# A change to a kernel

A Trainium2 kernel in Tile. Each change is traced through the code before it is run; then its result is given, and at the end why.

## The inputs

From the reference program:

~~~python
D_MODEL = 1024
BATCH = 1
SEQ = 1024
DEPTH = 1
RET_HEADS = 4
RET_QK_DIM = 128
RET_V_DIM = 256
RET_CHUNK = 128
RET_QK_W = RET_HEADS * RET_QK_DIM
RET_V_W = RET_HEADS * RET_V_DIM
NA_HEADS = 8
NA_HEAD_DIM = 64
NA_W = NA_HEADS * NA_HEAD_DIM
GRID_W = 64
NA_WIN_ROWS = 8
NA_WIN_COLS = 16
NA_Q_BLOCK_COLS = 16
NA_K_BLOCK_COLS = 32
NA_REL_ROWS = 2 * NA_WIN_ROWS - 1
NA_REL_COLS = 2 * NA_WIN_COLS - 1
D_FF = 2816
RMS_EPS = 1e-6
ROPE_BASE = 10000.0
NEG_INF = -1e30
MIX_SPLITS = (RET_QK_W, RET_QK_W, RET_V_W, RET_V_W, NA_W, NA_W, NA_W, D_MODEL, D_MODEL)
MIX_IN_W = sum(MIX_SPLITS)
kernel_name = "hybrid_retention_natten_macaron_block"
_drawn_inputs = setup_inputs
def setup_inputs(seed: int = 0) -> dict:
    key = jax.random.key(seed)
    ks = jax.random.split(key, 20)
    f32 = jnp.float32
    def w(k, shape, fan_in):
        return jax.random.normal(k, (DEPTH,) + shape, f32) * (fan_in ** -0.5)
    def gain(k):
        return 1.0 + 0.05 * jax.random.normal(k, (DEPTH, D_MODEL), f32)
    gamma0 = 1.0 - 2.0 ** (-5.0 - np.arange(RET_HEADS, dtype=np.float32))
    logit0 = jnp.asarray(np.log(gamma0 / (1.0 - gamma0)), f32)
    return {
        "x": jax.random.normal(ks[0], (BATCH, SEQ, D_MODEL), f32),
        "ffn1_pre_norm": gain(ks[1]),
        "ffn1_w_in": w(ks[2], (D_MODEL, 2 * D_FF), D_MODEL),
        "ffn1_w_out": w(ks[3], (D_FF, D_MODEL), D_FF),
        "ffn1_post_norm": gain(ks[4]),
        "mix_pre_norm": gain(ks[5]),
        "w_mix_in": w(ks[6], (D_MODEL, MIX_IN_W), D_MODEL),
        "ret_decay_fwd": logit0[None] + 0.1 * jax.random.normal(ks[7], (DEPTH, RET_HEADS), f32),
        "ret_decay_bwd": logit0[None] + 0.1 * jax.random.normal(ks[8], (DEPTH, RET_HEADS), f32),
        "na_rel_bias": 0.02 * jax.random.normal(ks[9], (DEPTH, NA_HEADS, NA_REL_ROWS, NA_REL_COLS), f32),
        "w_ret_out": w(ks[10], (RET_V_W, D_MODEL), RET_V_W),
        "w_na_out": w(ks[11], (NA_W, D_MODEL), NA_W),
        "w_mix_out": w(ks[12], (D_MODEL, D_MODEL), D_MODEL),
        "mix_post_norm": gain(ks[13]),
        "ffn2_pre_norm": gain(ks[14]),
        "ffn2_w_in": w(ks[15], (D_MODEL, 2 * D_FF), D_MODEL),
        "ffn2_w_out": w(ks[16], (D_FF, D_MODEL), D_FF),
        "ffn2_post_norm": gain(ks[17]),
    }
def setup_inputs(seed=0):
    import zlib
    import numpy as np
    out = dict(_drawn_inputs(seed))
    spreads = {}
    factors = {'na_rel_bias': 8.0, 'ffn2_post_norm': 3.635}
    for name, (base, spread) in spreads.items():
        noise = np.random.default_rng([zlib.crc32(name.encode()), seed]).standard_normal(out[name].shape)
        drawn = base * np.exp(spread * noise) if base else spread * noise
        out[name] = __import__('jax').numpy.asarray(drawn.astype(out[name].dtype))
    for name, factor in factors.items():
        out[name] = (out[name] * factor).astype(out[name].dtype)
    return out
~~~

## The kernel

This version passes the check below. Parts that the changes do not touch are left out, as marked.

~~~python
from contextlib import ExitStack
import numpy as np
import concourse.bass as bass
import concourse.tile as tile
from concourse import mybir
from concourse.masks import make_identity
from concourse._compat import with_exitstack
F32 = mybir.dt.float32
F32R = mybir.dt.float32r
AF = mybir.ActivationFunctionType
ALU = mybir.AluOpType
AX = mybir.AxisListType
PSUM = bass.MemoryType.PSUM
DRAM = bass.MemoryType.DRAM
P = 128
D = 1024
S = 1024
KT = D // P
TT = S // P
DFF = 2816
FT = DFF // P
EPS = 1e-6
RH = 4
NHP = 4
# ... lines 25 to 31 stand in the diff
class Core:
    def __init__(self, tc, const, wpool, psum, dram):
        self.tc, self.nc = tc, tc.nc
        self.const, self.wpool, self.psum, self.dram = const, wpool, psum, dram
        nc = self.nc
        self.ident = const.tile([P, P], F32, name="ident")
        make_identity(nc, self.ident)
        self.mhalf = const.tile([P, 8], F32, name="mhalf")
        nc.gpsimd.memset(self.mhalf, -0.5)
        self.small = None
    def split(self, h, l, src, scale=None, eng=None):
        nc = self.nc
        hf = h.bitcast(F32)
        if scale is None:
            nc.scalar.copy(h, src)
            (eng or nc.vector).tensor_tensor(l, src, hf, ALU.subtract)
        else:
            nc.scalar.activation(h, src, AF.Copy, scale=scale)
            nc.vector.scalar_tensor_tensor(l, src, scale, hf, op0=ALU.mult, op1=ALU.subtract)
    def store(self, dst, src):
        self.nc.gpsimd.dma_start(dst, src)
    def raw(self, src, n=D):
        raw = self.wpool.tile([P, D], F32, tag="wraw", name="wraw", bufs=3)
        self.nc.sync.dma_start(raw[:, :n], src)
        return raw
    def piece(self, src, eng=None):
        h = self.wpool.tile([P, 512], F32R, tag="wh", name="wh", bufs=8)
        l = self.wpool.tile([P, 512], F32R, tag="wl", name="wl", bufs=8)
        self.split(h, l, src, eng=eng)
        return h, l
# ... lines 62 to 72 stand in the diff
        r = self.small.tile([P, 8], F32, tag="rstd", name="rstd", bufs=4)
        self.nc.gpsimd.tensor_tensor(r[:, :n], ms, self.mhalf[:, :n], ALU.pow)
        return r
    def norm_T(self, x, gain, t, pool, put, ss=None):
        nc = self.nc
        xn = pool.tile([P, D], F32, tag="tmp", name="tmp", bufs=3)
        if ss is None:
# ... lines 80 to 83 left out
        with self.tc.high_priority(offset=100):
            nc.vector.tensor_scalar(ss[:, 2:3], ss[:, 0:1], ss[:, 1:2], EPS, ALU.add, ALU.add)
# ... lines 86 to 90 left out
    def flip(self, halves, t, put, tag="pt", bufs=2):
# ... lines 92 to 101 left out
    def out_proj(self, nk, lhs, wload, done, groups=((0, 1, 2), (3, 4, 5), (6, 7)), tail=3, lag=8, space=3):
# ... lines 103 to 113 left out
        for toks in groups:
            banks = {t: [self.bank() for _ in range(2)] for t in toks}
# ... lines 116 to 121 left out
            for t in toks:
                for k, a, w in last:
                    one(t, k, a, w)
                f = done(t, banks[t])
                if f is not None:
                    left.append([max(lag, max([e[0] for e in left], default=-space) + space), f])
        return [f for _, f in left]
class Filler:
    def __init__(self, gen):
        self.gen, self.marks = gen, set()
    def step(self):
        m = next(self.gen, "end")
        if m == "end":
            return False
# ... lines 136 to 142 stand in the diff
    def until(self, mark):
        while mark not in self.marks:
            assert self.step()
    def drain(self):
        while self.step():
            pass
class Ep:
    def __init__(self, c, pool, post, pre, half, resid, dst, put):
        self.c, self.pool, self.half, self.resid, self.dst, self.put = c, pool, half, resid, dst, put
        nc = c.nc
        self.post = pool.tile([P, D], F32, tag="gpost", name="gpost", bufs=1)
        nc.sync.dma_start(self.post, post)
        self.pre = None
        if pre is not None:
            self.pre = pool.tile([P, D], F32, tag="gpre", name="gpre", bufs=1)
            nc.sync.dma_start(self.pre, pre)
    def __call__(self, t, banks):
        c, nc = self.c, self.c.nc
        y = self.pool.tile([P, D], F32, tag="tmp", name="tmp", bufs=3)
        x = self.pool.tile([P, D], F32, tag="epx", name="epx", bufs=2)
        nc.sync.dma_start(x, self.resid(t))
        ss = c.small.tile([P, 3], F32, tag="ss3", name="ss3", bufs=6)
        f = 4.0 if self.half else 1.0
        for b in range(2):
            nc.scalar.activation(y[:, b * 512:(b + 1) * 512], banks[b], AF.Square,
                                 scale=(1.0 / 16.0 if self.half else 1.0 / 32.0), accum_out=ss[:, b:b + 1])
        nc.vector.tensor_scalar(ss[:, 2:3], ss[:, 0:1], ss[:, 1:2], f * EPS, ALU.add, ALU.add)
        r = c.rstd(ss[:, 2:3], 1)
        sx = c.small.tile([P, 3], F32, tag="ss3", name="ss3", bufs=6)
        for b in range(2):
            bs = slice(b * 512, (b + 1) * 512)
            nc.vector.scalar_tensor_tensor(y[:, bs], banks[b], r[:, 0:1], self.post[:, bs],
                                           op0=ALU.mult, op1=ALU.mult)
            (nc.gpsimd if t > 5 else nc.vector).tensor_tensor(x[:, bs], y[:, bs], x[:, bs], ALU.add)
            if self.pre is not None:
                nc.scalar.activation(y[:, bs], x[:, bs], AF.Square, scale=1.0 / 32.0, accum_out=sx[:, b:b + 1])
        (nc.sync.dma_start if self.pre is None else c.store)(self.dst(t), x)
        if self.pre is not None:
            return c.norm_T(x, self.pre, t, self.pool, self.put, sx)
class Winograd:
    NAMES = ("a11", "a12", "a22", "s1", "s2", "s3", "s4")
    def __init__(self, c, pools, tmp, bufs, spill=None):
        self.c, self.tmp, self.spill, self.s3_on_pool = c, tmp, spill, ()
        self.pools, self.bufs, self.ops = dict(zip(self.NAMES, (pools[i] for i in (0, 0, 1, 2, 2, 2, 2)))), bufs, {}
# ... lines 187 to 193 left out
    def put(self, t, g, pt):
# ... lines 195 to 203 left out
        if g == 0:
# ... lines 205 to 208 left out
            eng = nc.gpsimd if t in self.s3_on_pool else nc.vector
            eng.tensor_tensor(self.s3, h1, self.a21, ALU.subtract)
            eng.tensor_tensor(self.s3, self.s3, l1, ALU.add)
            return
        a21, s3 = self.a21, self.s3
        s1 = a21 if self.spill is None else tmp()
        c.split(*self.part("a22", ts), pt)
        nc.vector.tensor_tensor(s1, pt, a21, ALU.add)
        c.split(*self.part("s3", ts), s3)
        nc.vector.tensor_tensor(s3, pt, s3, ALU.subtract)
        c.split(*self.part("s1", ts), s1)
        c.split(*self.part("s2", ts), s3)
        nc.gpsimd.tensor_tensor(s3, h2, s3, ALU.subtract)
        nc.gpsimd.tensor_tensor(s3, s3, l2, ALU.add)
        return lambda: c.split(*self.part("s4", ts), s3, eng=nc.gpsimd)
def xslice(xop):
    def f(k, h):
        s = slice(h * 512, (h + 1) * 512)
# ... lines 227 to 242 stand in the diff
            g = self.c.raw(self.srcs[i][0])
            self.begun[i] = []
            for j, a in enumerate(("a11", "a12")):
                self.begun[i].append(self.c.bank())
                b = self.c.piece(g[:, j * 512:(j + 1) * 512])
                ah, al = self.x.op(a)
                for k in range(4):
                    self.c.mm3(self.begun[i][j], [p[:, k * P:(k + 1) * P] for p in b], (ah[:, k], al[:, k]),
                               k == 0, k == 3)
                    yield
    def lead(self, save=None, between=(), on_pool=()):
        n = self.held + self.saved
        for i in (*range(self.held, n), *range(self.held)):
            if i in self.begun:
                continue
            g = self.c.raw(self.srcs[i][0])
            eng = self.c.nc.gpsimd if i in on_pool else None
            ps = [self.product("a11", g[:, :512], eng), self.product("a12", g[:, 512:], eng)]
            if between:
                f = between.pop(0)()
                if f is not None:
                    between.append(f)
            if i >= self.held:
                sb = [save(), save()]
                for a, b in zip(sb, ps):
                    for p, s in self.pieces(a):
                        self.c.nc.scalar.copy(p, b[:, s])
                ps = sb
            self.begun[i] = ps
    @staticmethod
    def pieces(a):
        a = a if isinstance(a, list) else [a]
        n = 512 // len(a)
        return [(p, slice(j * n, (j + 1) * n)) for j, p in enumerate(a)]
    def behind(self, e):
# ... lines 278 to 284 stand in the diff
        b11, b21, b12, b22 = g[:, :512], g[:, 512:], u[:, :512], u[:, 512:]
        t1, t3, t4 = b11, b12, b21
        t2 = c.wpool.tile([P, 512], F32, tag="t2", name="t2", bufs=1)
        p1 = self.begun[i][0] if i in self.begun else self.product("a11", b11)
        c11 = out(0)
        for p, s in self.pieces(p1):
            nc.scalar.copy(c11[:, s], p)
        self.behind(tt(t1, b12, b11, ALU.subtract))
        tt(t2, b22, t1, ALU.subtract)
# ... lines 294 to 303 stand in the diff
        self.last = tt(c21, p7, c12, ALU.add).ins
        p5 = self.product("s1", t1)
        c22 = out(3)
        tt(c22, p5, c21, ALU.add)
        tt(c12, p5, c12, ALU.add)
        done(3)
        tt(t4, b21, t2, ALU.subtract)
        p4 = self.product("a22", t4)
        tt(c21, p4, c21, ALU.add)
        done(1)
        p3 = self.product("s4", b22)
        tt(c12, p3, c12, ALU.add)
        done(2)
def ffn_in(c, pairs, pool, put):
    nc = c.nc
    for i in range(FT):
# ... lines 320 to 332 stand in the diff
        self.c, self.tmp, self.dst = c, tmp, dst
    def __call__(self, i, gt):
        c, eng, j = self.c, self.c.nc.gpsimd, i // 2
        if i % 2 == 0:
            self.a11, self.a21 = gt[:, 512:], gt[:, :512]
            return
        a11, a21, a12, a22 = self.a11, self.a21, gt[:, 512:], gt[:, :512]
        s = [self.tmp.tile([P, 4, P], F32, tag="cmb", name="cmb", bufs=4).rearrange("p k t -> p (k t)")
             for _ in range(4)]
        for o, a, b, op in ((0, a21, a22, ALU.add), (2, a11, a21, ALU.subtract), (1, a22, s[2], ALU.subtract),
                            (3, a12, s[1], ALU.subtract)):
# ... lines 344 to 349 stand in the diff
    def __call__(self, src):
        p = self.pools[self.n % len(self.pools)]
        self.n += 1
        r = p.tile([P, 512], F32, tag="graw", name="graw", bufs=self.raws[p is not self.pools[0]])
        self.c.nc.sync.dma_start(r, src)
        a = [p.tile([P, 512], F32R, tag=g, name=g, bufs=self.pools.count(p)) for g in ("gh", "gl")]
        self.c.split(*a, r)
        return a
class Epilogue:
    def __init__(self, c, pool, post, pre, resid, dst, put):
        self.c, self.resid, self.dst, self.put = c, resid, dst, put
        self.src = post, pre
        self.post, self.pre = (None if g is None else pool.tile([P, D], F32, name=f"gain{i}")
                               for i, g in enumerate(self.src))
        ss = [c.small.tile([P, 6], F32, tag="ss4", name="ss4", bufs=TT) for _ in range(TT)]
        self.ss = [(s[:, :3], s[:, 3:]) for s in ss]
    def gains(self):
        for g, src in zip((self.post, self.pre), self.src):
            if g is not None:
                self.c.nc.sync.dma_start(g, src)
    def square(self, t, b, h, junk, out=None, eng=None):
        c = self.c
        c.nc.scalar.activation(junk, h, AF.Square, scale=1.0 / 16.0, accum_out=self.ss[t][0][:, b:b + 1])
        (eng or c.nc.gpsimd).tensor_tensor(h if out is None else out, h, self.post[:, b * 512:(b + 1) * 512], ALU.mult)
    def steps(self, t, x, halves):
        c, nc = self.c, self.c.nc
        ss, sx = self.ss[t]
        nc.vector.tensor_scalar(ss[:, 2:3], ss[:, 0:1], ss[:, 1:2], 4.0 * EPS, ALU.add, ALU.add)
        r = c.rstd(ss[:, 2:3], 1)
        yield
        for b, h in enumerate(halves):
            bs = slice(b * 512, (b + 1) * 512)
            nc.vector.scalar_tensor_tensor(x[:, bs], h, r[:, 0:1], x[:, bs], op0=ALU.mult, op1=ALU.add)
            nc.sync.dma_start(self.dst(t)[:, bs], x[:, bs])
            if self.pre is not None:
                nc.scalar.activation(h, x[:, bs], AF.Square, scale=1.0 / 32.0, accum_out=sx[:, b:b + 1])
        yield
        if self.pre is None:
            return
        nc.vector.tensor_scalar(sx[:, 2:3], sx[:, 0:1], sx[:, 1:2], EPS, ALU.add, ALU.add)
        r = c.rstd(sx[:, 2:3], 1)
        for b, h in enumerate(halves):
# ... lines 392 to 432 stand in the diff
        tt(q[1][:, u], b, q[0][:, u], ALU.add)
    def p5(u, b):
        nc.scalar.copy(q[2][:, u], b)
    def p7(u, b):
        tt(q[3][:, u], b, q[1][:, u], ALU.add)
        def more():
            xload(u)
            add(q[1][:, u], q[1][:, u], q[2][:, u], ALU.add)
            add(q[2][:, u], q[3][:, u], q[2][:, u], ALU.add)
            ep.square(u, 1, q[2][:, u], spare[u])
        later.extend((more, None))
    def p4(u, b):
        tt(q[3][:, u], b, q[3][:, u], ALU.add)
        ep.square(u, 0, q[3][:, u], b)
        later.extend(stages(u, (q[3][:, u], q[2][:, u])))
    def stages(t, halves):
        g = ep.steps(t, xs[t], halves)
        f = []
        return [lambda: next(g), lambda: next(g)] + [
            lambda: f.append(next(g)), lambda: f[0](*(("ps", 6) if i < 6 else ("pt", 2)))] * (ep.pre is not None)
    def p2(u, b):
        tt(q[0][:, u], b, q[0][:, u], ALU.add)
        ep.square(4 + u, 0, q[0][:, u], b)
    def p3(u, b):
        e = tt(q[1][:, u], b, q[1][:, u], ALU.add)
        out = q[1][:, u] if ep.pre is not None else q[3][:, u]
        ep.square(4 + u, 1, q[1][:, u], b if ep.pre is not None else spare[2 + u % 2], out, nc.vector if u == 3 else nc.gpsimd)
        g = ep.steps(4 + u, xs[4 + u], (q[0][:, u], out))
        next(g)
        rest.append(g)
        if u > 0:
            with c.tc.issue_after(e.ins):
                next(rest[u - 1])
        if u == 3:
            next(g)
        if ep.pre is not None:
# ... lines 469 to 506 stand in the diff
            side[n]()
        if n in xloads:
            xload(xloads[n])
        if later and i > 3:
# ... lines 511 to 513 left out
        if k == 0:
            banks = {u: c.bank() if i % 2 == 0 or u < 2 else c.bank("pt", 2) for u in range(4)}
        ab = operands.pop(n)
        if i == len(products) - 1 and k >= NK - 4:
            last.append((k, *ab))
        else:
            for u in range(4):
                one(u, k, *ab)
        if k == NK - 1:
            operand(n + 2)
# ... lines 524 to 530 stand in the diff
    def lhs(k, toks):
        n = len(toks) * P
        p0 = toks[0] * P
        raw = pool.tile([P, 384], F32, tag="graw", name="graw", bufs=2)
        h = pool.tile([P, 384], F32R, tag="gh", name="gh", bufs=3)
        l = pool.tile([P, 384], F32R, tag="gl", name="gl", bufs=3)
        c.nc.sync.dma_start(raw[:, :n], src(k)[:, p0:p0 + n])
        c.split(h[:, :n], l[:, :n], raw[:, :n])
        return {t: (h[:, j * P:(j + 1) * P], l[:, j * P:(j + 1) * P]) for j, t in enumerate(toks)}
    return lhs
def na_cores(c, pool, d, bias, fill, n0, n1, n2, side={}):
    nc = c.nc
    kop, qraw, qop, vop, ots, bts = {}, {}, {}, {}, {}, {}
    def qload(hp):
        qraw[hp] = [pool.tile([P, S], F32, tag="qraw", name="qraw", bufs=2) for _ in range(2)]
# ... lines 546 to 554 left out
    def load(hp):
        kr = pool.tile([P, S], F32, tag="kraw", name="kraw", bufs=1)
        nc.sync.dma_start(kr, d["nk"][hp])
        kop[hp] = [pool.tile([P, S], F32R, tag=f"k{e}", name=f"k{e}", bufs=2) for e in range(2)]
        for e in range(2):
            es, es_ = slice(64 * e, 64 * e + 64), slice(64 - 64 * e, 128 - 64 * e)
            for b in range(2):
                bs = slice(b * 512, b * 512 + 512)
                c.split(kop[hp][e][es, bs], kop[hp][e][es_, bs], kr[es, bs], eng=nc.gpsimd if hp and b else None)
# ... lines 564 to 625 left out
    for i in range(n + 2):
# ... lines 627 to 640 left out
        if 1 <= i <= n:
            hp, _, _, cb = units[i - 1]
# ... lines 643 to 645 left out
        if i >= 2:
            hp, _, rg, cb = units[i - 2]
# ... lines 648 to 651 left out
class Decays:
    def __init__(self, c, pool, logits, tabs):
        nc = c.nc
        t = pool.tile([P, 8, 6], F32, name="dect")
        x = pool.tile([P, 8], F32, name="decx")
        nc.sync.dma_start(x, logits)
        a, e, z, w, s, lg = (t[:, :, i] for i in range(6))
        nc.vector.tensor_scalar(a, x, -1.0, None, ALU.mult)
        nc.vector.tensor_tensor(a, a, x, ALU.min)
        nc.scalar.activation(e, a, AF.Exp)
        nc.vector.tensor_scalar(w, e, 2.0, None, ALU.add)
        nc.vector.reciprocal(w, w)
        nc.vector.tensor_tensor(z, e, w, ALU.mult)
        nc.vector.tensor_tensor(w, z, z, ALU.mult)
        nc.vector.memset(s, 1.0 / 17.0)
        for n in (15, 13, 11, 9, 7, 5, 3, 1):
            nc.vector.tensor_tensor(s, s, w, ALU.mult)
            nc.vector.tensor_scalar(s, s, 1.0 / n, None, ALU.add)
        nc.vector.tensor_tensor(s, s, z, ALU.mult)
        nc.vector.tensor_scalar(lg, x, 0.0, None, ALU.min)
        nc.vector.scalar_tensor_tensor(lg, s, -2.0, lg, op0=ALU.mult, op1=ALU.add)
        self.lg = lg
        tb = pool.tile([P, 4], F32, name="dectb")
        nc.sync.dma_start(tb, tabs[:, 256:260])
        df = pool.tile([P, 2, P], F32, name="decd")
        nc.sync.dma_start(df.rearrange("p a b -> p (a b)"), tabs[:, :256])
        self.qd = pool.tile([P, 2, RH], F32, name="decq")
        self.kd = pool.tile([P, 2, RH], F32, name="deck")
        self.gc = pool.tile([P, 2, RH], F32, name="decg")
        self.dm = pool.tile([P, RH, P], F32, name="decm")
        for b in range(2):
            ls = lg[:, 4 * b:4 * b + 4]
            nc.vector.tensor_scalar(self.qd[:, b], ls, tb[:, b:b + 1], None, ALU.mult)
            nc.vector.tensor_scalar(self.kd[:, b], ls, tb[:, 2 + b:3 + b], None, ALU.mult)
            nc.vector.tensor_scalar(self.gc[:, b], ls, 128.0, None, ALU.mult)
        for h in range(RH):
            nc.vector.tensor_scalar(self.dm[:, h], df[:, 0], lg[:, h:h + 1], None, ALU.mult)
            nc.vector.scalar_tensor_tensor(self.dm[:, h], df[:, 1], lg[:, 4 + h:5 + h], self.dm[:, h],
                                           op0=ALU.mult, op1=ALU.add)
        for q in (self.qd, self.kd, self.gc, self.dm):
            nc.scalar.activation(q, q, AF.Exp)
        for q in (self.kd, self.dm):
            nc.vector.tensor_scalar(q, q, RET_SCALE, None, ALU.mult)
# ... lines 695 to 699 left out
def ret_cores(c, pool, spool, d, dec, fill, n):
    nc = c.nc
    NC = TT
    def load(h):
        raw = {}
        for q in "kq":
            raw[q] = pool.tile([P, S], F32, tag=f"{q}raw", name=f"{q}raw", bufs=1)
            nc.sync.dma_start(raw[q], d[f"r{q}"][h])
        return raw
# ... lines 709 to 736 left out
    def update(h, b, kd, cc, v, old, new):
        up = c.bank()[:, :256]
# ... lines 739 to 772 left out
    def store(h, cc, yn):
        cs = slice(cc * P, (cc + 1) * P)
        rg = spool.tile([P, 2, P], F32, tag="rg", name="rg", bufs=2)
        nc.sync.dma_start(rg, d["rg"][2 * h:2 * h + 2, :, cs].rearrange("k p t -> p k t"))
        pt = c.bank("pt", 2)
        for j in range(2):
            nc.tensor.transpose(pt[:, j * P:(j + 1) * P], yn[:, j * P:(j + 1) * P], c.ident)
        nc.vector.tensor_tensor(rg, pt[:, :256].rearrange("p (k t) -> p k t", k=2), rg, ALU.mult)
        c.store(d["ry"][2 * h:2 * h + 2, :, cs].rearrange("k p t -> p k t"), rg)
    left = []
    raw = load(0)
# ... lines 784 to 786 left out
    for h in range(RH):
# ... lines 788 to 801 left out
        raw = load(h + 1) if h + 1 < RH else None
# ... lines 803 to 835 left out
    for e in left:
        fill(n[8])
        store(*e)
@with_exitstack
def trunk_layer(ctx: ExitStack, tc, x, g1a, w1i, w1o, g1b, gma, wmt, wnv, wrv, logits, dtab, rope, bias,
                wro, wno, wmo, gmb, g2a, w2i, w2o, g2b, out):
    nc = tc.nc
    const = ctx.enter_context(tc.tile_pool(name="const", bufs=1))
    wpool = ctx.enter_context(tc.tile_pool(name="w", bufs=1))
    psum = ctx.enter_context(tc.tile_pool(name="psum", bufs=1, space=PSUM))
    dram = ctx.enter_context(tc.tile_pool(name="dram", bufs=1, space=DRAM))
    edge = ctx.enter_context(tc.tile_pool(name="edge", bufs=1, side="right"))
    c = Core(tc, const, wpool, psum, dram)
    c.small = const
    edge.tile([P, 120], F32, name="edge")
    const.tile([P, 8], F32, name="pad")
# ... lines 852 to 857 stand in the diff
        "nq": dt("nq", [NHP, P, S]), "nk": dt("nk", [NHP, P, S]), "nv": dt("nv", [16, 64, 512]), "nvg": dt("nvg", [4, 4, P, 512]),
        "no": dt("no", [NHP, P, S]), "rq": dt("rq", [RH, P, S]), "rk": dt("rk", [RH, P, S]),
        "rv": dt("rv", [TT, P, D]), "rg": dt("rg", [8, P, S]), "ry": dt("ry", [8, P, S]),
        "sr": dt("sr", [8, P, S]), "sn": dt("sn", [8, P, S]), "z": dt("z", [8, P, S]), "m": dt("m", [8, P, S]),
# ... lines 862 to 865 left out
    def pool(stack, name, side="left"):
        return stack.enter_context(tc.tile_pool(name=name, bufs=1, side=side))
# ... lines 868 to 870 left out
    with tc.tile_pool(name="norm1", bufs=1) as ep:
        g = ep.tile([P, D], F32, tag="gpre", name="gpre", bufs=1)
        nc.sync.dma_start(g, g1a)
        for t in range(TT):
            xt = ep.tile([P, D], F32, tag="epx", name="epx", bufs=3)
            nc.sync.dma_start(xt, x[t * P:(t + 1) * P, :])
            f = c.norm_T(xt, g, t, ep, wx.put)()
            if f is not None:
                f()
        fin = Pairs(c, wx, [(w1i[i], w1i[FT + i]) for i in LeftFactors.order], 3, 3)
# ... lines 881 to 886 stand in the diff
    x0pool = pool(right, "x0", "right")
    x1_stack = ExitStack()
    x1pool = pool(x1_stack, "x1", "right")
    wx = Winograd(c, (x0pool, x1pool, spool), None, (4, 4, 2, 8, 8, 8, 8), d["a21"])
# ... lines 891 to 902 stand in the diff
    a21 = []
    def xh(t, k):
        return a21 if (t, k) == (1, 0) else wx.op(("a11", "a12", None, "a22")[2 * t + k])
    def vproj(src, groups, done):
        for toks in groups:
            banks = {t: c.bank() for t in toks}
            for k in range(KT):
                if k % 2 == 0:
                    w = ahead.pop(k // 2) if k // 2 in ahead else c.load_w(src[k // 2])
                for t in toks:
                    tt = slice((t % 4) * P, (t % 4 + 1) * P)
                    c.mm3(banks[t], [q[:, k % 4, tt] for q in xh(t // 4, k // 4)], w[k % 2], k == 0, k == KT - 1)
                    yield
            for t in toks:
                done(t, banks[t])
# ... lines 918 to 925 left out
        def f(t, b):
            e = ev()
            nc.scalar.copy(e[:, :512], b)
            c.store(d["rv"][t][:, j * 512:(j + 1) * 512], e[:, :512])
# ... lines 930 to 936 left out
    def first():
# ... lines 938 to 949 left out
    with tc.tile_pool(name="pa", bufs=1) as pa:
        evpool[:] = [pa]
        fill.drain()
# ... lines 953 to 959 left out
        for i, (_, _, f, g, fn) in enumerate(jobs):
# ... lines 961 to 964 left out
            def done(j):
                h = j % 2
                if fn == "rotary":
                    rotate(turners[j], half(), parts[j], *tabs[h])
                elif fn is not None:
                    nc.scalar.activation(parts[j], parts[j], fn)
                c.store((f, g)[j // 2][:, h * 512:(h + 1) * 512], parts[j])
            mx.run(i, part, done)
            if i == 2:
                x1pool = pool(x1_stack, "x1b", "right")
                a21[:] = [x1pool.tile([P, 4, 512], F32R, name=f"a21{q}") for q in "hl"]
                for k in range(2):
                    raw = c.raw(d["a21"][:, 2 * k:2 * k + 2].rearrange("p k t -> p (k t)"))
# ... lines 978 to 989 left out
    def gate(i, dst, halves=(0, 1)):
# ... lines 991 to 1002 left out
    def products():
# ... lines 1004 to 1015 left out
        for i in range(4, 8):
            raw = c.raw(d["no"][i - 4])
# ... lines 1018 to 1034 left out
    with tc.tile_pool(name="na", bufs=1) as na:
# ... lines 1036 to 1038 left out
    with tc.tile_pool(name="ret", bufs=1) as ret:
# ... lines 1040 to 1044 left out
    fill.drain()
# ... lines 1046 to 1050 left out
    for k in range(KT):
        raw = c.raw(d["ry"][k])
        c.split(yop[0][k // 4][:, k % 4], yop[1][k // 4][:, k % 4], raw)
    for i0 in (0, 3, 6):
        tiles = range(i0, min(i0 + 3, 8))
        m, z, w, banks = {}, {}, {}, {}
# ... lines 1057 to 1069 left out
        for i in tiles:
            for k in range(KT if i0 > 0 else 0):
                one(i, k)
            for h in range(2):
                hs = slice(h * 512, (h + 1) * 512)
                nc.vector.tensor_tensor(m[i][:, hs], banks[i][h], m[i][:, hs], ALU.mult)
                nc.vector.tensor_tensor(m[i][:, hs], m[i][:, hs], z[i][:, hs], ALU.add)
            c.store(d["m"][i], m[i])
# ... lines 1078 to 1084 left out
    with tc.tile_pool(name="ep2", bufs=1) as ep:
        rest = c.out_proj(KT, stream(c, gs, lambda k: d["m"][k]), lambda k: c.load_w(wmo[k]),
                          Ep(c, ep, gmb, g2a, False, rows(x1), rows(x2), wx.put))
        fin = Pairs(c, wx, [(w2i[i], w2i[FT + i]) for i in LeftFactors.order], 3, 1)
        def save():
            return [gs.tile([P, 384], F32, tag=n, name=n, bufs=3)[:, :256] for n in ("gh", "gl")]
        fin.lead(save, rest)
# ... lines 1092 to 1107 stand in the diff
    f = np.float32
    i = np.arange(P)
    dtab = np.zeros((P, 260), f)
    dtab[:, :P] = np.maximum(i[None, :] - i[:, None], 0)
    dtab[:, P:256] = np.maximum(i[:, None] - i[None, :], 0)
    dtab[:, 256], dtab[:, 257], dtab[:, 258], dtab[:, 259] = i + 1, P - i, P - 1 - i, i
    inv = (f(1.0) / (f(10000.0) ** np.linspace(0.0, 1.0, 64, dtype=f))).astype(f)
    ang = (np.arange(S, dtype=f)[:, None] * inv[None, :]).astype(f).T
    cos, sin = np.cos(ang).astype(f), np.sin(ang).astype(f)
    rope = np.stack([np.concatenate([cos, cos]), np.concatenate([sin, -sin])], axis=1)
    return dtab, np.ascontiguousarray(rope)
def _bias_tiles(rel):
    out = np.empty((4, 6, P, 2, 384), np.float32)
    q = np.arange(P)
    k = np.arange(384)
    for rg in range(2):
        for v, cb in enumerate((0, 1, 3)):
            qr, qc = (8 * rg + q // 16)[:, None], (16 * cb + q % 16)[:, None]
            kr, kc = (4 * rg + k // 32)[None], (KEY_OFF[cb] + k % 32)[None]
            rs, ws = np.clip(qr - 4, 0, 8), np.clip(qc - 8, 0, 48)
            ok = (kr >= rs) & (kr < rs + 8) & (kc >= ws) & (kc < ws + 16)
            ri, ci = np.clip(kr - qr + 7, 0, 14), np.clip(kc - qc + 15, 0, 30)
            t = np.where(ok[None], rel[:, ri, ci], np.float32(-1e30))
            out[:, rg * 3 + v] = t.reshape(4, 2, P, 384).transpose(0, 2, 1, 3)
    return out
def _tiles_T(w, k):
# ... lines 1134 to 1140 stand in the diff
    a = {n: np.asarray(v)[0] for n, v in inputs.items()}
    def gain(n):
        return np.ascontiguousarray(np.broadcast_to(a[n][None], (P, D)))
    wm = a["w_mix_in"]
    wt = np.concatenate([wm[:, 0:1024], wm[:, 2048:4096], wm[:, 4608:6656]], axis=1)
    dtab, rope = _consts()
    logits = np.concatenate([a["ret_decay_fwd"], a["ret_decay_bwd"]])
    wno = _tiles_T(a["w_na_out"], 4).reshape(4, 2, P, 512).transpose(0, 2, 1, 3).reshape(4, P, D)
    arrays = [
        a["x"], gain("ffn1_pre_norm"), _tiles_T(a["ffn1_w_in"], KT), _quads(a["ffn1_w_out"]),
        gain("ffn1_post_norm"), gain("mix_pre_norm"), _tiles_T(wt, KT),
        wm[:, 4096:4608].reshape(4, 2, P, 512).transpose(0, 2, 1, 3).reshape(4, P, D),
        wm[:, 1024:2048].reshape(4, 2, P, 2, 512).transpose(3, 0, 2, 1, 4).reshape(2, 4, P, D), np.broadcast_to(logits[None], (P, 8)), dtab, rope,
        _bias_tiles(a["na_rel_bias"]), _tiles_T(a["w_ret_out"], KT), wno, a["w_mix_out"].reshape(KT, P, D),
# ... lines 1155 to 1161 stand in the diff
        feeds[f"in_{i}_dram"] = v
        args.append(nc.dram_tensor(f"in_{i}_dram", v.shape, mybir.dt.from_np(v.dtype), kind="ExternalInput").ap())
    args.append(nc.dram_tensor("out_0_dram", (S, D), F32, kind="ExternalOutput").ap())
    with tile.TileContext(nc) as tc:
        trunk_layer(tc, *args)
    r = _run(nc, [feeds], core_ids=[0])
    return r.results[0]["out_0_dram"].reshape(1, S, D)
~~~

## The check

Each version is built for the chip and then run in the instruction-level simulator with its race detector on. The run must end, and the outputs must be finite and agree with the reference within bounds. A version can fail by a data race, a semaphore race, a deadlock, NaN or inf, wrong values, a read of memory that it has not written, or a refusal by the build. The simulator fills memory that was never written with NaN and refuses most reads of bytes that still belong to an earlier tile. Tile gives a tile its slot at its first write; tiles of one tag take their slots in the order in which the code first writes them, while other ready work may be reordered; a deadlock over slots is found when the kernel is built.

## Change 1, to the kernel above

~~~diff
--- before.py
+++ after.py
@@ -25,7 +25,6 @@
 NA_FILL = (12, 2, 2)
 RET_FILL = (14, 2, 2, 4, 2, 3, 0, 1, 2)
 FLIP_FILL = (8, 8, 8, 8, 2)
-LOADS = (0, 2, 4, 6, 9, 12, 14, 17, 20, 23, 26, 29)
 NA_UNITS = ((0, 0, 0), (3, 1, 0), (1, 0, 1), (1, 0, 2), (4, 1, 1), (4, 1, 2), (2, 0, 3), (5, 1, 3))
 KEY_OFF = (0, 8, 24, 32)
 RET_SCALE = 128 ** -0.5
@@ -62,11 +61,11 @@
     def load_w(self, src):
         raw = self.raw(src)
         return [self.piece(raw[:, b * 512:(b + 1) * 512]) for b in range(2)]
-    def mm3(self, ps, a, b, start, stop):
+    def mm3(self, ps, a, b, start, stop, more=False):
         mm = self.nc.tensor.matmul
-        mm(ps, a[0], b[0], start=start, stop=False)
-        mm(ps, a[0], b[1], start=False, stop=False)
-        mm(ps, a[1], b[0], start=False, stop=stop)
+        mm(ps, a[0], b[0], start=start, stop=False, skip_group_check=more)
+        mm(ps, a[0], b[1], start=False, stop=False, skip_group_check=more)
+        mm(ps, a[1], b[0], start=False, stop=stop, skip_group_check=more)
     def bank(self, tag="ps", bufs=6):
         return self.psum.tile([P, 512], F32, tag=tag, name=tag, bufs=bufs)
     def rstd(self, ms, n):
@@ -136,7 +135,7 @@
         if m is not None:
             self.marks.add(m)
         return True
-    def __call__(self, n):
+    def __call__(self, n=1):
         for _ in range(n):
             if not self.step():
                 return
@@ -227,16 +226,19 @@
         return xop[0][k // 4][:, k % 4, s], xop[1][k // 4][:, k % 4, s]
     return f
 class Pairs:
-    def __init__(self, c, x, srcs, held, saved=0):
-        self.c, self.x, self.srcs, self.held, self.saved = c, x, srcs, held, saved
+    def __init__(self, c, x, srcs, held, saved=0, side=None):
+        self.c, self.x, self.srcs, self.held, self.saved, self.side = c, x, srcs, held, saved, side
         self.begun = {}
         self.last = None
-    def product(self, a, b, eng=None):
-        bank = self.c.bank()
+    def product(self, a, b, eng=None, onto=None):
+        bank = self.c.bank() if onto is None else onto
         ah, al = self.x.op(a)
         b = self.c.piece(b, eng)
         for k in range(4):
-            self.c.mm3(bank, [p[:, k * P:(k + 1) * P] for p in b], (ah[:, k], al[:, k]), k == 0, k == 3)
+            self.c.mm3(bank, [p[:, k * P:(k + 1) * P] for p in b], (ah[:, k], al[:, k]),
+                       onto is None and k == 0, k == 3, onto is not None)
+        if self.side is not None:
+            self.side()
         return bank
     def leads(self):
         for i in range(self.held):
@@ -278,7 +280,7 @@
         if self.last is not None:
             self.c.tc.add_manual_dep(e.ins, self.last.name, mybir.DependencyInfo(
                 mybir.DependencyClass.NoSync, mybir.DependencyReason.DATA), reason="order")
-    def run(self, i, out, done):
+    def run(self, i, out, done, chain=False):
         c, nc = self.c, self.c.nc
         tt = nc.vector.tensor_tensor
         g, u = (c.raw(a) for a in self.srcs[i])
@@ -294,10 +296,13 @@
         p6 = self.product("s2", t2)
         c12 = out(2)
         tt(c12, p6, c11, ALU.add)
-        p2 = self.begun[i][1] if i in self.begun else self.product("a12", b21)
-        for p, s in self.pieces(p2):
-            tt(c11[:, s], p, c11[:, s], ALU.add)
-        done(0)
+        if chain and i not in self.begun:
+            done(0, self.product("a12", b21, onto=p1))
+        else:
+            p2 = self.begun[i][1] if i in self.begun else self.product("a12", b21)
+            for p, s in self.pieces(p2):
+                tt(c11[:, s], p, c11[:, s], ALU.add)
+            done(0)
         self.behind(tt(t3, b22, b12, ALU.subtract))
         p7 = self.product("s3", t3)
         c21 = out(1)
@@ -320,13 +325,15 @@
         gate = [pool.tile([P, 512], F32, tag=f"c{j}", name=f"c{j}", bufs=2) for j in range(2)]
         gt = pool.tile([P, S], F32, tag="gt", name="gt", bufs=3)
         up = gt[:, :512], gt[:, 512:]
-        def done(j):
+        def done(j, src=None):
             if j < 2:
-                nc.scalar.activation(gate[j], gate[j], AF.Silu)
+                nc.scalar.activation(gate[j], gate[j] if src is None else src, AF.Silu)
             if j in (1, 2):
                 nc.vector.tensor_tensor(up[j % 2], gate[j % 2], up[j % 2], ALU.mult)
-        pairs.run(i, (*gate, *up).__getitem__, done)
+        pairs.run(i, (*gate, *up).__getitem__, done, True)
         put(i, gt)
+    pairs.side.drain()
+    pairs.side = None
 class LeftFactors:
     order = [j + h * FT // 2 for j in range(FT // 2) for h in range(2)]
     def __init__(self, c, tmp, dst):
@@ -344,6 +351,33 @@
             eng.tensor_tensor(s[o], a, b, op)
         for n, a in zip(Winograd.NAMES, (a11, a12, a22, *s)):
             c.store(self.dst[n][:, j * 512:(j + 1) * 512], a)
+def right_factors(c, pool, w_out, dst, first):
+    nc = c.nc
+    tt = nc.vector.tensor_tensor
+    for _ in range(first):
+        yield
+    for k in range(FT // 2):
+        g, u = (pool.tile([P, D], F32, tag="wq", name="wq", bufs=2) for _ in range(2))
+        t2 = pool.tile([P, 512], F32, tag="wt", name="wt", bufs=1)
+        nc.sync.dma_start(g, w_out[k, 0])
+        nc.sync.dma_start(u, w_out[k, 1])
+        b11, b21, b12, b22 = g[:, :512], g[:, 512:], u[:, :512], u[:, 512:]
+        yield
+        yield
+        yield
+        tt(b11, b12, b11, ALU.subtract)
+        c.store(dst["s1"][:, k * 512:(k + 1) * 512], b11)
+        yield
+        tt(t2, b22, b11, ALU.subtract)
+        c.store(dst["s2"][:, k * 512:(k + 1) * 512], t2)
+        yield
+        tt(b12, b22, b12, ALU.subtract)
+        c.store(dst["s3"][:, k * 512:(k + 1) * 512], b12)
+        yield
+        tt(b21, b21, t2, ALU.subtract)
+        c.store(dst["a22"][:, k * 512:(k + 1) * 512], b21)
+        yield
+        yield
 class Blocks:
     def __init__(self, c, pools, raws):
         self.c, self.pools, self.raws, self.n = c, pools, raws, 0
@@ -392,41 +426,17 @@
             bs = slice(b * 512, (b + 1) * 512)
             nc.vector.scalar_tensor_tensor(h, x[:, bs], r[:, 0:1], self.pre[:, bs], op0=ALU.mult, op1=ALU.mult)
         yield lambda *a: c.flip(halves, t, self.put, *a)
-def ffn_out(c, tiles, q, blocks, w_out, gl, ep, side={}):
+def ffn_out(c, xtiles, spare, q, blocks, w_out, fac, gl, ep, side={}):
     nc = c.nc
     NK = FT // 2
     tt, add = nc.vector.tensor_tensor, nc.gpsimd.tensor_tensor
-    spare = [t[2][:, 3] for b in tiles for t in b]
     later, rest, flips, xs = [], [], [], {}
-    def quad(k, i, j):
-        return tiles[i][j][k // 4][:, k % 4]
-    def load(i, j, n):
-        m = min(4, NK - 4 * n)
-        nc.sync.dma_start(tiles[i][j][n][:, :m], w_out[2 * i + j][:, n * 2048:n * 2048 + m * 512]
-                          .rearrange("p (k f) -> p k f", k=m))
     def xload(t):
-        if t < 4 or ep.pre is None:
-            tile = (tiles[0][1] + tiles[0][0])[t // 2]
-            xs[t] = tile[:, t % 2 * 2:t % 2 * 2 + 2].rearrange("p k f -> p (k f)")
-            nc.sync.dma_start(xs[t], ep.resid(t))
+        if t // 2 < len(xtiles):
+            xs[t] = xtiles[t // 2][:, t % 2 * 2:t % 2 * 2 + 2].rearrange("p k f -> p (k f)")
         else:
-            xs[t] = c.raw(ep.resid(t))
-    order = []
-    def sub(out, a, b):
-        e = nc.gpsimd.tensor_tensor(out, a, b, ALU.subtract).ins
-        if order:
-            c.tc.add_manual_dep(e, order[-1].name, mybir.DependencyInfo(
-                mybir.DependencyClass.NoSync, mybir.DependencyReason.DATA), reason="order")
-        order.append(e)
-    def t1(k):
-        sub(quad(k, 0, 0), quad(k, 0, 1), quad(k, 0, 0))
-    def t2(k):
-        sub(spare[k % 4], quad(k, 1, 1), quad(k, 0, 0))
-    def t3(k):
-        sub(quad(k, 0, 1), quad(k, 1, 1), quad(k, 0, 1))
-    def t4(k):
-        t2(k)
-        sub(quad(k, 0, 0), quad(k, 1, 0), spare[k % 4])
+            xs[t] = c.wpool.tile([P, D], F32, tag="wraw", name="wraw", bufs=3)
+        nc.sync.dma_start(xs[t], ep.resid(t))
     def p1(u, b):
         nc.scalar.copy(q[0][:, u], b)
     def p6(u, b):
@@ -469,38 +479,33 @@
             flips.extend(next(rest[j]) for j in ((), (), (0,), (1, 2, 3))[u])
         if u == 2 and 7 not in xs:
             xload(7)
-    def b11(k):
-        if k < 4:
-            if k % 2 == 0:
-                raws.append(c.raw(w_out[0][:, k * 512:(k + 2) * 512]))
-            return raws[-1][:, k % 2 * 512:k % 2 * 512 + 512]
-        return quad(k, 0, 0)
-    raws = []
-    products = (("a11", b11, p1), ("s1", lambda k: quad(k, 0, 0), p5),
-                ("s2", lambda k: spare[k % 4], p6), ("s3", lambda k: quad(k, 0, 1), p7),
-                ("a22", lambda k: quad(k, 0, 0), p4), ("a12", lambda k: quad(k, 1, 0), p2),
-                ("s4", lambda k: quad(k, 1, 1), p3))
+    raws, quads = {}, {"a11": (0, 0), "a12": (1, 0), "s4": (1, 1)}
+    def raw(n, k):
+        if k % 2 == 0:
+            m = min(2, NK - k)
+            raws[n] = c.wpool.tile([P, D], F32, tag="wraw", name="wraw", bufs=3)
+            if n in quads:
+                i, j = quads[n]
+                nc.sync.dma_start(raws[n][:, :m * 512].rearrange("p (k f) -> p k f", k=m),
+                                  w_out[k:k + m, j, :, i * 512:(i + 1) * 512].rearrange("k p f -> p k f"))
+            else:
+                nc.sync.dma_start(raws[n][:, :m * 512], fac[n][:, k * 512:(k + m) * 512])
+        return c.piece(raws[n][:, k % 2 * 512:k % 2 * 512 + 512])
+    products = (("a11", p1), ("s1", p5), ("s2", p6), ("s3", p7), ("a22", p4), ("a12", p2), ("s4", p3))
     steps = [(i, k) for i in range(len(products)) for k in range(NK)]
-    loads = dict(zip(LOADS, ((0, 0, 1), (0, 0, 2), (0, 0, 0),
-                             *((i, j, n) for i, j in ((0, 1), (1, 1), (1, 0)) for n in range(3)))))
     xloads = {n: 4 + j for j, n in enumerate((68, 69, 70) if ep.pre is not None else (59, 62, 65, 68))}
     operands, banks, last = {}, {}, []
-    def prepare(n):
-        for f, n0 in zip((t1, t2, t3, t4), (8, 19, 24, 30)):
-            if 0 <= n - n0 < NK:
-                f(n - n0)
     def operand(n):
         if n < len(steps) and n not in operands:
             i, k = steps[n]
-            operands[n] = blocks(gl[products[i][0]][:, k * 512:(k + 1) * 512]), c.piece(products[i][1](k))
+            name = products[i][0]
+            g = blocks(gl[name][:, k * 512:(k + 1) * 512])
+            operands[n] = g, raw(name, k)
     def one(u, k, a, b):
         c.mm3(banks[u], [p[:, u * P:(u + 1) * P] for p in a], b, k == 0, k == NK - 1)
     for n, (i, k) in enumerate(steps):
         for m in range(2):
             operand(n + m)
-        if n in loads:
-            load(*loads[n])
-        prepare(n)
         if n == NK:
             ep.gains()
         if n in side:
@@ -524,7 +529,7 @@
             for u in range(4):
                 for e in last:
                     one(u, *e)
-                products[i][2](u, banks[u])
+                products[i][1](u, banks[u])
     assert not later
     return flips
 def stream(c, pool, src):
@@ -852,6 +857,7 @@
     def dt(name, shape):
         return dram.tile(shape, F32, name=name)
     gl = [{n: dt(f"g{i}{n}", [P, FT // 2 * 512]) for n in Winograd.NAMES} for i in range(2)]
+    wf = [{n: dt(f"w{i}{n}", [P, FT // 2 * 512]) for n in ("s1", "s2", "s3", "a22")} for i in range(2)]
     x1, x2 = dt("x1", [S, D]), dt("x2", [S, D])
     d = {
         "a21": dt("a21", [P, 4, 512]),
@@ -881,6 +887,7 @@
         fin.lead(lambda: early.tile([P, 512], F32, tag="lead", name="lead", bufs=6), on_pool=(3, 4, 5, 0))
     g0 = pool(left, "gl10")
     with tc.tile_pool(name="fin1", bufs=1) as fp:
+        fin.side = Filler(right_factors(c, fp, w1o, wf[0], 21))
         ffn_in(c, fin, fp, LeftFactors(c, early, gl[0]))
     right.close()
     spool = pool(left, "s1")
@@ -891,12 +898,12 @@
     ep_stack, g_stack = ExitStack(), ExitStack()
     ep = pool(ep_stack, "ep1")
     g1 = pool(g_stack, "gl11")
-    b11, b12, b21, b22 = ([p.tile([P, 4, 512], F32, tag="x", name="x", bufs=n) for p, n in q] for q in (
-        ((x0pool, 4),) * 3, ((x1pool, 2), (x1pool, 2), (x0pool, 4)), ((spool, 8),) * 3, ((spool, 8),) * 3))
+    xt = [x1pool.tile([P, 4, 512], F32, tag="x", name="x", bufs=2) for _ in range(2)]
+    junk = spool.tile([P, 4, 512], F32, tag="x", name="junk", bufs=8)
     q = [p.tile([P, 4, 512], F32, tag="x", name="q", bufs=n) for p, n in ((ep, 2), (ep, 2), (spool, 8), (spool, 8))]
     ahead = {}
     fo = Epilogue(c, ep, g1b, gma, rows(x), rows(x1), wx.put)
-    rest = ffn_out(c, [[b11, b12], [b21, b22]], q, Blocks(c, (g0, g1, g1, g1), (1, 3)), w1o, gl[0], fo,
+    rest = ffn_out(c, xt, [junk[:, i] for i in range(4)], q, Blocks(c, (g0, g1, g1, g1), (1, 3)), w1o, wf[0], gl[0], fo,
                    {n: (lambda j=j: ahead.update({j: c.load_w(wnv[j])})) for j, n in enumerate((65, 66))})
     g_stack.close()
     wx.tmp = pool(g_stack, "cmb1")
@@ -1092,16 +1099,17 @@
         for f in rest:
             f()
     with tc.tile_pool(name="fin2", bufs=1) as fp:
+        fin.side = Filler(right_factors(c, fp, w2o, wf[1], 21))
         ffn_in(c, fin, fp, LeftFactors(c, cmb, gl[1]))
     left.close()
     a_stack.close()
     g_stack.close()
     g0, g1, w2 = (pool(right, n, "right") for n in ("gl20", "gl21", "w2"))
-    tiles = [[[w2.tile([P, 4, 512], F32, tag="x", name="x", bufs=12) for _ in range(3)] for _ in range(2)]
-             for _ in range(2)]
+    xt = [w2.tile([P, 4, 512], F32, tag="x", name="x", bufs=5) for _ in range(4)]
+    junk = w2.tile([P, 4, 512], F32, tag="x", name="junk", bufs=5)
     with tc.tile_pool(name="out2", bufs=1) as op:
         q = [op.tile([P, 4, 512], F32, tag="q", name="q", bufs=4) for _ in range(4)]
-        ffn_out(c, tiles, q, Blocks(c, (g0, g1, g0, g1), (2, 2)), w2o, gl[1],
+        ffn_out(c, xt, [junk[:, i] for i in range(4)], q, Blocks(c, (g0, g1, g0, g1), (2, 2)), w2o, wf[1], gl[1],
                 Epilogue(c, op, g2b, None, rows(x2), rows(out), None))
     right.close()
 def _consts():
@@ -1134,7 +1142,7 @@
     return np.ascontiguousarray(w.reshape(k, P, -1, P).transpose(2, 1, 0, 3).reshape(-1, P, k * P))
 def _quads(w):
     k, f = w.shape
-    return np.ascontiguousarray(w.reshape(2, k // 256, P, 2, f // 2).transpose(0, 3, 2, 1, 4).reshape(4, P, -1))
+    return w.reshape(2, k // 256, P, 2, f // 2).transpose(1, 3, 2, 0, 4).reshape(k // 256, 2, P, -1)
 def kernel(**inputs):
     import concourse.bacc as _bacc
     from concourse.bass_utils import run_bass_kernel_spmd as _run
@@ -1155,7 +1163,7 @@
         gain("mix_post_norm"), gain("ffn2_pre_norm"), _tiles_T(a["ffn2_w_in"], KT),
         _quads(a["ffn2_w_out"]), gain("ffn2_post_norm"),
     ]
-    nc = _bacc.Bacc("TRN2", target_bir_lowering=False, num_devices=1)
+    nc = _bacc.Bacc("TRN2", target_bir_lowering=False, num_devices=1, dynamic_dma_scratch_size=4096)
     feeds, args = {}, []
     for i, v in enumerate(arrays):
         v = np.ascontiguousarray(v)
~~~

### Trace

1. The diff, in order:
   - `LOADS` goes.
   - `mm3` gains `more`, passed on as `skip_group_check`.
   - `Filler.__call__` gets default `n=1`.
   - `Pairs` gets `side` and `product(..., onto=)`. `run` gets `chain`, which puts the a12 product on the bank of p1.
   - `ffn_in.done` takes `src`. `ffn_in` passes `chain=True` and drains the side generator.
   - `right_factors` is new: tags `wq` (2 slots of 4 KiB) and `wt` (1 slot of 2 KiB), with stores to `wf`.
   - `ffn_out` loses its resident quads and the Pool subtractions. Every right operand now comes through a `wraw` tile (3 slots), from `w_out` or `fac`. `xload` uses `xtiles`, else `wraw`.
   - `wf` DRAM tiles are new. `trunk_layer` builds `xt` and `junk`: two xtiles in the first call, four in the second.
   - `_quads` has a new layout.
   - The DMA scratch size becomes 4096.

2. Chained bank. p1 is four `mm3` calls with start at k = 0 over the whole [128, 512] bank, so the written-bits of all its columns are set. `nc.scalar.copy(c11[:, s], p)` reads the bank, and Tile orders the later write behind that read. The a12 product then runs with start False throughout, so it adds, as the Trainium skill's PSUM page states for set bits. No other group enters that bank, since its tile stays live. The engine copy changes no bits. The bank becomes a11·b11 + a12·b21, the same value as the old c11.
   `done(0, bank)` writes `gate[0] = Silu(bank)` after `tt(c12, p6, c11)` has read c11. The activation reads PSUM and writes SBUF, which is legal for ScalarE. When i is in `begun`, the old branch runs and `src` is None. This closes.

3. Does the side generator finish, and in order? Each k yields 3 + 1 + 1 + 1 + 2 = 8 times. With 21 first, that is 21 + 88 = 109 steps. The products of fin1 number 22·7 − 12 = 142, and those of fin2 are 22·7 − 8 = 146. `drain` takes any remainder. `lead` runs before `fin.side` is set, so `side` is None there.
   In tag `wq`, trip k + 1 writes g and u after the four stores of trip k were issued, so each slot wait points at earlier work.

4. Algebra of the factors. `_quads` reshapes to (i, kk, p, j, f) and transposes to (kk, j, p, i, f), giving `w_out[k, j][p, i*512+f]`. `g = w_out[k, 0]` holds b11 and b21, and `u` holds b12 and b22.
   - s1 = b12 − b11.
   - s2 = b22 − s1.
   - s3 = b22 − b12.
   - a22 = b21 − s2.

   These equal the removed t1 to t4. `quads` a11 (0, 0), a12 (1, 0) and s4 (1, 1) match the old `quad(k, 0, 0)`, `quad(k, 1, 0)` and `quad(k, 1, 1)`. For k = 10, m = 1 and the slice is one block. The `wf` bytes are all stored before `ffn_out` reads them under the same names, and they are DRAM tiles that Tile tracks. The values agree.

5. Space. `fin1` and `fin2` grow by 10 KiB, and the scratch shrinks from 16 KiB to 4 KiB per partition, if its unit is bytes per partition. The total cannot be formed from the printed lines. The new stores are 128 rows each, about 8 per DMA engine, so a smaller ring still takes them.

6. `wraw` slots in `ffn_out`, first trips. At n = 0, `operand(0)` writes raw a11 k = 0 and `operand(1)` uses its second half. `operand(2)` writes the next raw. Each raw is freed when its two pieces are split, so at most about two are live. A middle trip such as n = 33, product s3, k = 0, is the same. Pieces have 8 slots of `wh`; the two `load_w` calls at 65 and 66 hold four of them, and the operands in flight hold three. That fits.

7. Last product in the first call. `products` has 7 entries and NK = 11, so s4 covers n = 66 to 76. `ep.pre` is `gma`, so `xloads` is {68: 4, 69: 5, 70: 6}. There `xtiles` has length 2. For t = 4, `t // 2 < len(xtiles)` reads 2 < 2, which is false, and the same holds for 5 and 6. All three take `tag="wraw"` with `bufs=3`. Before the change s4 read `quad(k, 1, 1)` from resident tiles, so no weight raw was needed after this point. Now s4 takes a raw at k = 0, 2, 4, 6, 8 and 10. Do both uses fit in three slots?

8. By hand, in code order of first writes:
   - n = 67: `operand(68)` writes raw k = 2.
   - n = 68: `xload(4)` writes xs4.
   - n = 69: `operand(70)` writes raw k = 4, then `xload(5)` writes xs5, on the slot of raw k = 2 or an older one.
   - n = 70: `operand(71)` splits the second half of raw k = 4, and `xload(6)` takes that slot once freed. The three slots now hold xs4, xs5 and xs6.
   - n = 71: `operand(72)`, s4 k = 6, calls `raw`, whose DMA needs a fourth slot.

9. Who frees xs4? Its readers are in `ep.steps(4 + u, xs[4 + u], ...)`, created only in `p3`. The first `next(g)` does only the sum of squares and `rstd`; the second does `scalar_tensor_tensor(x[:, bs], h, ...)`. `p3(0, b)` runs after the last k of s4, on `banks[0]`, which needs the matmuls for k = 6 to 10. Those need the piece of raw k = 6.
   So raw k = 6 waits for xs4, xs5 or xs6 to be released, and each release waits for the s4 banks. xs5 and xs6 are read later still. The `later` entries concern t < 4, which live in `xtiles`. Same-tag order keeps raw k = 6 behind the xs writes, so reordering cannot avoid the cycle. The cycle is closed.

10. Second call. `xtiles` has length 4, so t = 0 to 7 all land in `xt`, and `wraw` serves raws only. `w2` holds 4 + 1 tiles for 5 slots. No cycle there. `junk[:, i]` supplies four [128, 512] scratch areas for `spare`, written before any use.

11. Weighing. The PSUM chaining, the factors and the layout hold. The slot cycle in the first `ffn_out` does not depend on timing: three residual tiles pin all of `wraw` while four further weight raws are still due. It should be met when the slots are assigned at build, before any value is computed. The forecast is a deadlock over the slots of `wraw`.

Verdict before the run: it deadlocks (chance of passing: 4 in 100).

### Result

The version deadlocked.

~~~text
DeadlockException: Deadlock detected!
Tile wraw_5778 (needed by I-5779, InstDMACopy from kernel.py::489) is waiting for a slot of tag 'wraw' (without tag= or offset=, a tile's tag is its name) of pool 'w' (bufs=3); all of that tag's slots are held by wraw_5683, wraw_5715, wraw_5744.
Tile gh_5842 (needed by I-5844, InstTensorCopy from kernel.py::45) is waiting for a slot of tag 'gh' (without tag= or offset=, a tile's tag is its name) of pool 'gl10' (bufs=1); all of that tag's slots are held by gh_5774.
Tile ps_5976 (needed by I-5984, InstMatmult from kernel.py::66) is waiting for a slot of tag 'ps' (without tag= or offset=, a tile's tag is its name) of pool 'psum' (bufs=6); all of that tag's slots are held by ps_5630, ps_5631, ps_5632, ps_5633, ps_5974, ps_5975.
If the tiles on a line above must be live at the same time, raise bufs= for their tag or give some of them another tag.
  line 1173, in kernel: with tile.TileContext(nc) as tc:
~~~

## Trying a fix

Steps 7 to 9 found this fault: wraw_5683, wraw_5715 and wraw_5744 are xs4 to xs6, and wraw_5778 is s4's raw at k = 6. The residual loads must claim slots without starving later raws; moving them to 74, 75 and 76 keeps three buffers.

~~~diff
--- before.py
+++ after.py
@@ -494,5 +494,5 @@
     products = (("a11", p1), ("s1", p5), ("s2", p6), ("s3", p7), ("a22", p4), ("a12", p2), ("s4", p3))
     steps = [(i, k) for i in range(len(products)) for k in range(NK)]
-    xloads = {n: 4 + j for j, n in enumerate((68, 69, 70) if ep.pre is not None else (59, 62, 65, 68))}
+    xloads = {n: 4 + j for j, n in enumerate((74, 75, 76) if ep.pre is not None else (59, 62, 65, 68))}
     operands, banks, last = {}, {}, []
     def operand(n):
~~~

Raw k = 8 is written at n = 73 and raw k = 10 at n = 75, before `xload(5)`. At 74 only xs4 is held, and xs6 takes a slot after the last raw is split. xs7 still follows xs4's last read. Eight `wh` slots cover four `ahead` pieces and the last four products. The space total, the 4096-byte scratch setting and the second call's later code remain unproved, but a pass is likely. Chance of passing: 83 in 100.

The patched version passed the check.

The pass confirms that claiming slots for tokens 4 to 6 at n = 74, 75 and 76 leaves `wraw` enough slots for the remaining weight raws; the patched version was not run on a chip. The patch cures the fault and keeps the change whole. It places each of those three residual loads six steps later in the code. The eight `wh` slots hold the four `ahead` pieces and the pieces of s4's last four steps, not of four products. The second call's list needs no mending, since `xtiles` holds its eight tokens.

## Why change 1 failed

A new tile on a full tag waits until a held tile has had its last use, and tiles of one tag are first written in code order. When every slot of a tag is held by a tile whose last use depends on the next request of that tag, the wait therefore closes a cycle. One such tile alone does not: in the patched version xs4 is held while raw k = 10 takes another slot. The rule comes from the stated check, the order from the code.

The kernel before the change also loaded these tokens with `c.raw`, but s4 read `quad(k, 1, 1)` from resident tiles, so no weight tile of s4 queued behind them.

On a chip. The build stops while the instructions are being ordered, so no program exists and nothing reaches a chip.

The trace in hindsight. Steps 7 to 9 decided it. The message bears out the tag and its three held slots, and the passing run bears out that the residual tiles came too early, as the patched version changes nothing else. Step 6 is false in "the operands in flight hold three": `last` keeps k = 7 to 10, four operands, so with the four pieces of `load_w` all 8 slots are used. Step 11 is false in "four further weight raws are still due": k = 6, 8 and 10 are three. Step 5 rests on a guessed scratch unit and left-out lines. The patched version keeps the chained bank, the factors, the new layout and the smaller scratch and passes, which settles those doubts for the check.

To carry over. When tiles stream through a tag that also holds long-lived tiles, list that tag's first writes in code order and check that at each one some slot is free, or can be freed by work that does not depend on the new tile.
